# A change to a kernel

A Trainium2 kernel in raw Bass. Each change is traced through the code before it is run; then its result is given, and at the end why.

## The inputs

From the reference program:

~~~python
D_MODEL = 1024
BATCH = 1
SEQ = 256
DEPTH = 1
CHUNK = 64
N_PREV_CHUNKS = 8
BAND = N_PREV_CHUNKS + 1
D_MIX = D_MODEL
HEAD_DIM = 64
ATTN_WIDTH = D_MIX // 2
N_ATTN_HEADS = ATTN_WIDTH // HEAD_DIM
CONV_WIDTH = D_MIX // 4
CONV_K = 3
POOL_WIDTH = D_MIX - ATTN_WIDTH - CONV_WIDTH
POOL_WINDOWS = (2, 4, 8, 16)
N_POOL_GROUPS = len(POOL_WINDOWS)
POOL_GROUP = POOL_WIDTH // N_POOL_GROUPS
REL_CLIP = 128
D_IN = 3 * ATTN_WIDTH + 3 * CONV_WIDTH + POOL_WIDTH
D_FF = 4 * D_MODEL
EPS = 1e-6
NEG_INF = -1e30
DEPTH_2 = 2
MEM_DIM = D_MODEL // 4
MEM_HEADS = MEM_DIM // HEAD_DIM
MEM_LEN = 256
FOX_DIM = D_MODEL - MEM_DIM
FOX_HEADS = FOX_DIM // HEAD_DIM
CONV_DIM = D_MODEL - MEM_DIM
CONV_WIDTH_2 = 31
Q_BLOCK = 128
D_FF_2 = ((8 * D_MODEL // 3 + 127) // 128) * 128
N_EXPERTS = 8
TOP_K = 2
EXPERT_FF = 7 * D_MODEL // 2
EXPERT_BLOCK = 128
N_FOX = (DEPTH_2 + 1) // 2
N_CONV = DEPTH_2 // 2
NEG_INF_2 = -1e30
_drawn_inputs = setup_inputs
def setup_inputs(seed=0):
    out = dict(first_inputs(seed))
    for name, value in second_inputs(seed + 1).items():
        if name != "x":
            out[name + "_2"] = value
    return out
def setup_inputs(seed=0):
    import zlib
    import numpy as np
    out = dict(_drawn_inputs(seed))
    spreads = {}
    factors = {'q_norm_g': 6.065,
     'k_norm_g': 6.351,
     'rel_bias': 5.111,
     'norm_mix_2': 8.0,
     'norm_mem_2': 8.0,
     'norm_ffn_2': 5.003,
     'g_mq_2': 8.0,
     'g_mk_2': 8.0,
     'fox_g_q_2': 8.0,
     'fox_g_k_2': 8.0,
     'conv_b_in_2': 8.0,
     'conv_dw_b_2': 31.204,
     'conv_ln_g_2': 41.022,
     'conv_ln_b_2': 64.0}
    for name, (base, spread) in spreads.items():
        noise = np.random.default_rng([zlib.crc32(name.encode()), seed]).standard_normal(out[name].shape)
        drawn = base * np.exp(spread * noise) if base else spread * noise
        out[name] = __import__('jax').numpy.asarray(drawn.astype(out[name].dtype))
    for name, factor in factors.items():
        out[name] = (out[name] * factor).astype(out[name].dtype)
    return out
~~~

## The kernel

This version passes the check below. Parts that the changes do not touch are left out, as marked.

~~~python
from contextlib import ExitStack
import concourse.bass as bass
from concourse import mybir
F32 = mybir.dt.float32
F32R = mybir.dt.float32r
I32 = mybir.dt.int32
U32 = mybir.dt.uint32
ALU = mybir.AluOpType
ACT = mybir.ActivationFunctionType
AX_X = mybir.AxisListType.X
P = 128
D = 1024
KT = D // P
S = 256
NB = S // P
HD = 64
EPS = 1e-6
GRAN = 2048
NRAW = 6
NSPLIT = 3
REL_HEADS = 8
FOX_HEADS = 12
MEM_HEADS = 4
CONV_K = 3
POOL_WINDOWS = (2, 4, 8, 16)
DW_K = 31
CONV_TILES = 6
PE_TAPS = 16
N_DIAG = 12
N_EXPERTS = 8
EXPERT_FF = 3584
MOE_CHUNKS = EXPERT_FF // 512
MOE_GRANULES = 6 * MOE_CHUNKS
MOE_TSTEPS = 3 + MOE_CHUNKS
AHEAD = 3
PICKG_CHUNK, GATHER_CHUNK = 3, MOE_CHUNKS - 1
NORM1, NORM2, NMEM0, NMIX0, NFFN0, NMEM1, NMIX1, NFFN1 = range(8)
A_STAGES = ("norm1", "mix0", "norm2", "nmix0", "mix1", "nffn0", "nmix1", "mix2", "nffn1")
A_TILES = 12
MEM_CHUNKS = range(2, 6)
GQ0, GK0, GFQ, GFK, GMQ0, GMK0, GMQ1, GMK1 = range(8)
REL_LEN = 2 * 255 + 1
def bcast(ap, n):
    return bass.AP(ap.tensor, ap.offset, [*[list(d) for d in ap.ap], [0, n]])
def a_at(buf, name, kt, n=1):
    i = (A_STAGES.index(name) * KT + kt) % A_TILES
    return buf[:, i:i + n, :]
def plan():
    at, n = {}, dict(g=0, t=0, j=0, h=0)
    kinds = []
    def stage(name, g=0, t="", j=0, h=0):
        at[name] = dict(n)
        n["g"] += g
        n["t"] += len(t)
        kinds.extend(t)
        n["j"] += j
        n["h"] += h
# ... lines 58 to 86 left out
def block_kernel(nc, a, out):
    at, tkinds = plan()
# ... lines 89 to 92 left out
    stream = []
    def rows(w, r0, kts, c0, n):
        return w[r0:r0 + kts * P, c0:c0 + n].rearrange("(t p) n -> p t n", p=P)
    def project(w, c0, n):
        for half in range(2):
            stream.append(([rows(w, half * 512, 4, c0, n)], 4, n))
# ... lines 99 to 106 left out
    FOXW = FOX_HEADS * HD
    FOX_JOBS = [(3 * FOXW, FOX_HEADS)] + [(c * 384, 384) for c in range(6)] + [(3 * FOXW + FOX_HEADS, 256)]
    CONV_JOBS = [(0, 512), (512, 512), (1024, 512), (1536, 256)]
# ... lines 110 to 122 left out
    for c0, n in FOX_JOBS:
# ... lines 124 to 135 left out
    for c0, n in CONV_JOBS:
# ... lines 137 to 139 left out
    NG = len(stream)
# ... lines 141 to 146 left out
    def moe_first(c):
        return 0 if c == 0 else 4 + 6 * (c - 1)
    ctx = ExitStack()
    with ctx:
        def sb(name, shape, dt=F32, stack=ctx):
            return stack.enter_context(nc.sbuf_tensor(name, shape, dt))
        def sem(name):
            return ctx.enter_context(nc.semaphore(name))
# ... lines 155 to 176 left out
        sc = sb("sc", [P, 2, NB, S], stack=mixers)
        pr = sb("pr", [P, 2, NB, S], stack=mixers)
        pT = sb("pT", [P, 2, NB * S], stack=mixers)
        nmax = sb("nmax", [P, 2, NB], stack=mixers)
        psumr = sb("psumr", [P, 4, NB], stack=mixers)
# ... lines 182 to 185 left out
        relT = sb("relT", [P, REL_HEADS, 384], stack=layer)
# ... lines 187 to 201 left out
        decay = sb("decay", [P, FOX_HEADS, S], stack=layer)
# ... lines 203 to 207 left out
        negc = sb("negc", [P, NB, FOX_HEADS], stack=layer)
# ... lines 209 to 265 left out
        bank = [ctx.enter_context(nc.psum_tensor(f"bank{i}", [P, 512], F32)) for i in range(8)]
        rel_rows_dram = nc.dram_tensor("rel_rows_dram", (REL_HEADS, REL_LEN + 1), F32, kind="Internal").ap()
        rel_band_dram = nc.dram_tensor("rel_band_dram", (REL_HEADS, P, 384), F32, kind="Internal").ap()
# ... lines 269 to 281 left out
        s_psum, s_sb, s_max, s_exp = sem("s_psum"), sem("s_sb"), sem("s_max"), sem("s_exp")
# ... lines 283 to 296 left out
        def raw_at(g, n):
            return raw[:, g % NRAW, 0:n]
        def n_el(g):
            return stream[g][1] * stream[g][2] if g < NG else GRAN
        def act_steps(t):
            return sum(k in "ab" for k in tkinds[:t + 1])
        def dve_steps(t):
            return sum(k in "bd" for k in tkinds[:t + 1])
        CHUNK_STEP = {c: c - 1 + (c >= PICKG_CHUNK) + 2 * (c > GATHER_CHUNK) for c in range(1, MOE_CHUNKS + 1)}
        PICKG_STEP, GATHER_STEP = PICKG_CHUNK - 1, GATHER_CHUNK + 1
        TA, TD, TM = act_steps(len(tkinds)), dve_steps(len(tkinds)), len(tkinds)
        def plain_jobs(j):
            return sum(not o for o in is_out_job[:j + 1])
        LOADS = dict(
# ... lines 311 to 323 left out
        HEADS2 = [(None, 6 + h // 2, 6 + h // 2, h % 2 * HD, kvm2, 256 + h * HD, h) for h in range(MEM_HEADS)]
        def keys(kind, b):
            return S if kind is None else (b + 1) * P
        def pt_at(kind, b, kt):
            return (kt * NB + b if kind is None else kt + b) * P
        MQ1, MQ2 = 3 * FOXW + FOX_HEADS, 1536
        memq, memk = qT[:, 6:8, :], kT[:, 6:8, :]
        at_x = dict(norm2=4, ff0=4, nmix0=8, nffn0=12, ff1=12, nmix1=16, nffn1=20, moe=20)
        HM = SM = 2 * FF1_CHUNKS
        def tokens(t):
            return t.rearrange("(b p) d -> p b d", p=P)
# ... lines 335 to 352 left out
            def load(i, k, src, kts):
                g = NG + k
                sp.wait_ge(lo_made, i * MOE_GRANULES + (g - NRAW + 1))
                sp.dma_start(raw_at(g, GRAN).rearrange("p (t n) -> p t n", t=kts),
                             src.rearrange("a (t p) n -> p (a t) n", p=P)).then_inc(raw_in[g % NRAW], 16)
# ... lines 358 to 385 left out
        def _(pool):
# ... lines 387 to 389 left out
            def roots(mean, sums, count, width, done):
                own[0] += 1
                pool.tensor_scalar(mean, sums, 1.0 / count, EPS, ALU.mult, ALU.add).then_inc(pool_own, 1)
                pool.wait_ge(pool_own, own[0])
                pool.tensor_tensor(done, mean, mhalf[:, 0:width], ALU.pow)\
                    .then_inc(rstd_made if count == D else qroot_made, 1)
            def norm(n):
                pool.wait_ge(ss_made, 2 * (n + 1))
                roots(ms[:, n, :], ss[:, n, :], D, NB, rstd[:, n, :])
            def heads_norm(q, nh):
                pool.wait_ge(qss_made, q + 1)
                if q >= 1:
                    pool.wait_ge(qk_made, q)
                roots(qss[:, 1, 0:NB * nh], qss[:, 0, 0:NB * nh], HD, NB * nh, qss[:, 2, 0:NB * nh])
# ... lines 404 to 427 left out
        def _(pe):
            def tstep(t, sources, base=None):
                if base is None:
                    if t >= 2:
                        if tkinds[t - 2] in "bd":
                            pe.wait_ge(t_dve, dve_steps(t - 2))
                        else:
                            pe.wait_ge(t_act, act_steps(t - 2))
                    b = bank[6 + t % 2]
                for k, src in enumerate(sources):
                    mm = pe.transpose(b[:, k * P:(k + 1) * P], src, ident[:])
                mm.then_inc(t_psum, 1)
            def parts3(outs, hi, lo, wh, wl, start, stop):
                for o, h, l in zip(outs, wh, wl):
                    pe.matmul(o, hi, h, start=start, stop=False)
                    pe.matmul(o, hi, l, start=False, stop=False)
                for o, h in zip(outs, wh):
                    mm = pe.matmul(o, lo, h, start=False, stop=stop)
                return mm
            def across(g, n, lhs, kt0, outs, first, last, middle=None):
                slot = g % NSPLIT
                for kk in range(4):
                    if kk == 2 and middle is not None:
                        middle()
                    wh = w_hi[:, slot, kk * n:(kk + 1) * n]
                    wl = w_lo[:, slot, kk * n:(kk + 1) * n]
                    for b, o in enumerate(outs):
                        mm = parts3([o], lhs(0, kt0 + kk, b), lhs(1, kt0 + kk, b), [wh], [wl],
                                    first and kk == 0, last and kk == 3)
                mm.then_inc(w_used, 1)
            def down(g, lhs, kt0, outs, first, last):
                slot = g % NSPLIT
                for kk in range(2):
                    wh = [w_hi[:, slot, kk * D + h * 512:kk * D + (h + 1) * 512] for h in range(2)]
                    wl = [w_lo[:, slot, kk * D + h * 512:kk * D + (h + 1) * 512] for h in range(2)]
                    for b, o in enumerate(outs):
                        mm = parts3(o, lhs(0, kt0 + kk, b), lhs(1, kt0 + kk, b), wh, wl,
                                    first and kk == 0, last and kk == 1)
                mm.then_inc(w_used, 1)
            def a_tile(name):
                return lambda part, kt, b: a_at((a_hi, a_lo)[part], name, kt)[:, 0, b * P:(b + 1) * P]
            def norm_t(name, half, src, made, count):
                pe.wait_ge(made, count)
                for s in (2 * half, 2 * half + 1):
                    tstep(at[name]["t"] + s, [src[:, b, kt * P:(kt + 1) * P] for kt in (2 * s, 2 * s + 1)
                                              for b in range(NB)])
            def x_t(name, half):
                norm_t(name, half, x, x_upd, at_x[name] - 2 + 2 * half)
            def norm_ready(name, half):
                pe.wait_ge(t_dve, dve_steps(at[name]["t"] + 2 * half + 1))
            def job(j, g, n, name, norm, middle):
                outs = [bank[2 * (j % 2) + b][:, 0:n] for b in range(NB)]
                for half in range(2):
                    if norm:
                        norm_ready(name, half)
                    pe.wait_ge(lo_made, g + half + 1)
                    across(g + half, n, a_tile(name), 4 * half, outs, half == 0, half == 1,
                           middle if half == 0 else None)
            def jobs(stage, widths, name, norm=False):
                for k, n in enumerate(widths):
                    j = at[stage]["j"] + k
                    if j >= 2:
                        pe.wait_ge(j_act, plain_jobs(j - 2))
                        pe.wait_ge(j_dve, plain_jobs(j - 2))
                    job(j, at[stage]["g"] + 2 * k, n, name, norm and k == 0, None)
            def out_jobs(stage, mixed, name):
                j, g = at[stage]["j"], at[stage]["g"]
                for k in range(2):
                    pe.wait_ge(j_act, plain_jobs(j + k - 2))
                    pe.wait_ge(j_dve, plain_jobs(j + k - 2))
                    outs = [bank[2 * ((j + k) % 2) + b][:] for b in range(NB)]
                    for half in range(2):
                        if k == 1 and half == 1:
                            x_t(name, 0)
                        pe.wait_ge(lo_made, g + 2 * k + half + 1)
                        across(g + 2 * k + half, 512, a_tile(mixed), 4 * half, outs, half == 0, half == 1)
            def mem_half(g, half, middle=None):
                pe.wait_ge(lo_made, g + 1)
                across(g, 512, lambda part, kt, b: (m_hi, m_lo)[part][:, kt, b * P:(b + 1) * P], 4 * half,
                       [bank[4][:], bank[5][:]], half == 0, half == 1, middle)
            def mem_job(stage, name):
                mem_half(at[stage]["g"], 1, lambda: x_t(name, 0))
                x_t(name, 1)
            def mem_t(t, c, loads):
                if c in MEM_CHUNKS:
                    pe.wait_ge(mem_in, 16 * loads)
                    s = c - MEM_CHUNKS[0]
                    tstep(t, [mem[:, b, kt * P:(kt + 1) * P] for kt in (2 * s, 2 * s + 1) for b in range(NB)])
                    return t + 1
                return t
            def cols_t(t, src, cols):
                tstep(t, [src[:, b, c:c + P] for c in cols for b in range(NB)])
            def heads(first, todo, between=None):
                for i in range(len(todo) + 2):
                    if i < len(todo):
                        h = first + i
                        kind, qt, kt_, r = todo[i][:4]
                        if i >= 2:
                            pe.wait_ge(s_exp, h - 1)
                        for b in range(NB):
                            o = bank[i % 2][:, b * S:b * S + keys(kind, b)]
                            mm = pe.matmul(o, qT[r:r + HD, qt, b * P:(b + 1) * P], kT[r:r + HD, kt_, 0:keys(kind, b)],
                                           start=True, stop=kind is None)
                            if kind is not None:
                                mm = pe.matmul(o[:, b * P:(b + 1) * P], ident_r[:], mask_r[:, kind, b, b * P:(b + 1) * P],
                                               start=False, stop=True)
                        mm.then_inc(s_psum, 1)
                    if 1 <= i <= len(todo):
                        h = first + i - 1
                        kind = todo[i - 1][0]
                        pe.wait_ge(s_exp, h + 1)
                        if i - 1 >= 2:
                            pe.wait_ge(p_sb, h - 1)
                        for b in range(NB):
                            for kt in range(keys(kind, b) // P):
                                at_col = pt_at(kind, b, kt)
                                mm = pe.transpose(bank[2 + (i - 1) % 2][:, at_col:at_col + P],
                                                  pr[:, (i - 1) % 2, b, kt * P:(kt + 1) * P], ident[:])
                        mm.then_inc(p_psum, 1)
                    if i >= 2:
                        h = first + i - 2
                        kind, v, vc = todo[i - 2][0], *todo[i - 2][4:6]
                        pe.wait_ge(p_sb, h + 1)
                        if i - 2 >= 2:
                            pe.wait_ge(o_sb, 2 * (h - 1))
                        for b in range(NB):
                            tiles = keys(kind, b) // P
                            for kt in range(tiles):
                                at_col = pt_at(kind, b, kt)
                                mm = pe.matmul(bank[4 + (i - 2) % 2][:, b * HD:(b + 1) * HD],
                                               pT[:, (i - 2) % 2, at_col:at_col + P],
                                               v[:, kt, vc:vc + HD], start=kt == 0, stop=kt == tiles - 1)
                        mm.then_inc(o_psum, 1)
                    if between is not None:
                        between(i)
            pe.wait_ge(start_in, 32)
            for half in range(2):
                norm_t("norm1", half, x, x_in[half], 16)
            jobs("in0", [512] * 5, "norm1", norm=True)
            t = at["conv0"]["t"]
            pe.wait_ge(j_act, plain_jobs(at["in0"]["j"] + 4))
            pe.wait_ge(j_dve, plain_jobs(at["in0"]["j"] + 4))
            for k in range(4):
                cols_t(t + k, proj0, [1536 + 256 * k, 1536 + 256 * k + P])
            pe.wait_ge(qk_made, 2)
            t = at["qk0"]["t"]
            for k in range(4):
                cols_t(t + k, proj0, [256 * k, 256 * k + P])
            pe.wait_ge(t_act, act_steps(t + 3))
            pe.wait_ge(mask_made, 2)
            heads(at["heads0"]["h"], HEADS0)
            pe.wait_ge(m_made, 1)
            pe.wait_ge(s_exp, at["heads0"]["h"] + REL_HEADS)
            for k in range(2):
                mm = pe.matmul(bank[0][:, k * S:(k + 1) * S], pool_w[:, k, :], mT[:, k, :], start=True, stop=True)
            mm.then_inc(pool_psum, 1)
            pe.wait_ge(o_sb, 2 * (at["heads0"]["h"] + REL_HEADS))
            for k in range(2):
                cols_t(at["mix0"]["t"] + k, mix, [256 * k, 256 * k + P])
            pe.wait_ge(t_dve, dve_steps(at["mix0"]["t"] + 1))
            pe.wait_ge(cp_lo, 2)
            out_jobs("out0", "mix0", "norm2")
            def f_tile(buf):
                return lambda p, kt, b: (f_hi, f_lo)[p][:, buf, kt, b * P:(b + 1) * P]
            accs = [[bank[2 * b + h][:] for h in range(2)] for b in range(NB)]
            g, t = at["ff0"]["g"], at["ff0"]["t"]
            norm_ready("norm2", 0)
            for c in range(FF0_CHUNKS + 1):
                ups = [bank[4 + b][:] for b in range(NB)]
                if c < FF0_CHUNKS:
                    if c >= 1:
                        pe.wait_ge(f_made, 2 * c)
                    pe.wait_ge(lo_made, g + 1)
                    across(g, 512, a_tile("norm2"), 0, ups, True, False, (lambda: x_t("norm2", 1)) if c == 0 else None)
                    g += 1
                t = mem_t(t, c, 1)
# ... lines 604 to 612 left out
                if c < FF0_CHUNKS:
                    pe.wait_ge(lo_made, g + 1)
                    if c == 0:
                        norm_ready("norm2", 1)
                    across(g, 512, a_tile("norm2"), 4, ups, False, True)
                    g += 1
                if c >= 1:
# ... lines 620 to 626 left out
            mem_job("mem0", "nmix0")
            jobs("in1", [n for _, n in FOX_JOBS], "nmix0", norm=True)
            pe.wait_ge(kv_act, 1)
            pe.wait_ge(kv_dve, 1)
# ... lines 631 to 655 left out
            def beside_heads1(i):
                if i == 3:
                    pe.wait_ge(qk_made, 6)
                    cols_t(at["qk1"]["t"] + 6, proj1, [MQ1, MQ1 + P])
                    cols_t(at["qk1"]["t"] + 7, kvm1, [0, P])
                if i == 7:
                    pe.wait_ge(t_act, act_steps(at["qk1"]["t"] + 7))
# ... lines 663 to 712 left out
            def taps(k):
                if k >= 2:
                    pe.wait_ge(dw_acc, k - 1)
                for i in range(PE_TAPS):
                    pe.wait_ge(diag_made, k * PE_TAPS + i + 1)
                    mm = pe.matmul(bank[6 + k % 2][:, 0:S], diag[:, (k * PE_TAPS + i) % N_DIAG, :], glu[:, k, i:i + S],
                                   start=i == 0, stop=i == PE_TAPS - 1)
                    mm.then_inc(tap_used, 1)
                means = {4: (0, 1, 2), 5: (3,)}.get(k, ())
                for done in means:
                    channel_mean(done)
            def channel_mean(k):
                return pe.matmul(bank[0][:, 0:S], onesm[:], dwy[:, k, :], start=k == 0, stop=k == CONV_TILES - 1)
# ... lines 726 to 764 left out
            def xg_tile(part, kt, b):
                return (xg_hi, xg_lo)[part][:, kt, :]
            pe.wait_ge(x_upd, at_x["moe"])
            def gather(k, dst):
                for kk in range(4):
                    kt = 4 * k + kk
                    for b in range(NB):
                        for part in (z_hi, z_lo):
                            mm = pe.matmul(dst[:, kk * P:(kk + 1) * P], part[:, b, kt * P:(kt + 1) * P], pick[:, b, :],
                                           start=b == 0 and part is z_hi, stop=b == NB - 1 and part is z_lo)
                mm.then_inc(t_psum, 1)
            def scatter():
                for b in range(NB):
                    for half in range(2):
                        pe.matmul(bank[2 - 2 * b + half][:], pickgT[:, b * P:(b + 1) * P],
                                  y_sb[:, half * 512:(half + 1) * 512], start=True, stop=True).then_inc(sc_psum, 1)
            pe.wait_ge(zlo_made, NB)
            pe.wait_ge(pick_made, 1)
# ... lines 783 to 788 left out
                def t_free(k):
                    pe.wait_ge(t_dve, i * MOE_TSTEPS + (TD + 2 + k - 1))
                def w_ready(k):
                    pe.wait_ge(lo_made, i * MOE_GRANULES + (NG + k + 1))
                def chunk_t(c):
                    pe.wait_ge(h_made, i * MOE_CHUNKS + (HM + c))
                    t_free(CHUNK_STEP[c])
                    for kt in range(4):
                        mm = pe.transpose(bank[6 + (TM + CHUNK_STEP[c]) % 2][:, kt * P:(kt + 1) * P],
                                          mf_sb[:, (c - 1) % 2, 1, kt * P:(kt + 1) * P], ident[:])
                    mm.then_inc(t_psum, 1)
# ... lines 800 to 846 left out
        def _(act):
# ... lines 848 to 850 left out
            def chained(ins):
                own[0] += 1
                ins.then_inc(act_own, 1)
                act.wait_ge(act_own, own[0])
            def hi(g):
                act.wait_ge(raw_in[g % NRAW], raw_count[g])
                if g >= NSPLIT:
                    act.wait_ge(w_used, g - NSPLIT + 1)
                n = n_el(g)
                act.activation(w_hi[:, g % NSPLIT, 0:n], raw_at(g, n), ACT.Copy).then_inc(hi_made, 1)
            def hi_to(g):
                while done[0] <= min(g, NG + AHEAD - 1):
                    hi(done[0])
                    done[0] += 1
            def gains(n, s):
                return [gcol[:, n, 2 * s + k:2 * s + k + 1] for k in range(2)]
            def t_hi(t, dst, scales=(1.0, 1.0)):
                act.wait_ge(t_psum, t + 1)
                src = bank[6 + t % 2]
                if scales[0] == 1.0:
                    act.activation(dst, src[:].rearrange("p (k s) -> p k s", k=2), ACT.Copy).then_inc(t_act, 1)
                else:
                    act.activation(dst[:, 0, :], src[:, 0:S], ACT.Copy, scale=scales[0])
                    act.activation(dst[:, 1, :], src[:, S:2 * S], ACT.Copy, scale=scales[1]).then_inc(t_act, 1)
            def squares(n, src, scratch):
                if n >= 1:
                    act.wait_ge(ss_made, 2 * n)
                for b in range(NB):
                    act.activation(scratch[:, b, :], src[:, b, :], ACT.Square, accum_out=ss[:, n, b:b + 1])\
                        .then_inc(ss_made, 1)
            def norm_hi(name, n, half):
                for s in (2 * half, 2 * half + 1):
                    t_hi(at[name]["t"] + s, a_at(a_hi, name, 2 * s, 2), gains(n, s))
            def mem_hi(t, c, n):
                if c in MEM_CHUNKS:
                    s = c - MEM_CHUNKS[0]
                    t_hi(t, m_hi[:, 2 * s:2 * s + 2, :], gains(n, s))
                    return t + 1
                return t
            def out_norm(stage, name, n):
                g = at[stage]["g"]
                hi_to(g + 4)
                norm_hi(name, n, 0)
                hi_to(g + 5)
                act.wait_ge(w_used, g + 3)
                norm_hi(name, n, 1)
                squares(n, x, mix)
                if g + 6 < NG:
                    hi_to(g + 6)
            def mem_out(stage, name, n, m, dst):
                g = at[stage]["g"]
                hi_to(g + 2)
                norm_hi(name, n, 0)
                norm_hi(name, n, 1)
                hi_to(g + 3)
                act.wait_ge(w_used, g + 1)
                act.wait_ge(rstd_made, m + 1)
                act.activation(dst, bank[4][:], ACT.Copy, scale=rstd[:, m, 0:1]).then_inc(kv_act, 1)
                squares(n, x, squares_ff)
                act.wait_ge(rstd_made, n + 1)
            def copy_out(j, g_end, dst, n):
                act.wait_ge(w_used, g_end + 1)
                act.activation(dst, bank[2 * (j % 2)][:, 0:dst.shape[-1]], ACT.Copy, scale=rstd[:, n, 0:1]).then_inc(j_act, 1)
            def exps(first, todo, before=None):
                for i in range(len(todo) + 1):
                    if before is not None:
                        before(i)
                    h = first + i
                    if i < len(todo):
                        act.wait_ge(s_max, h + 1)
                        if i >= 2:
                            act.wait_ge(p_psum, h - 1)
                        if i >= 4:
                            act.wait_ge(o_sb, 2 * (h - 3))
                        for b in range(NB):
                            n = keys(todo[i][0], b)
                            src = bank[i % 2][:, b * S:b * S + n] if todo[i][0] is None else sc[:, i % 2, b, 0:n]
                            ins = act.activation(pr[:, i % 2, b, 0:n], src, ACT.Exp, bias=nmax[:, i % 2, b:b + 1],
                                                 accum_out=psumr[:, i % 4, b:b + 1])
                        ins.then_inc(s_exp, 1)
                    if i >= 1:
                        act.wait_ge(p_psum, h)
                        if i - 1 >= 2:
                            act.wait_ge(o_psum, h - 2)
                        n = NB * S if todo[i - 1][0] is None else 3 * P
                        act.activation(pT[:, (i - 1) % 2, 0:n], bank[2 + (i - 1) % 2][:, 0:n], ACT.Copy).then_inc(p_sb, 1)
            def square_heads(src, c0, nh, at_col=0):
                if squared[0] >= 1:
                    act.wait_ge(qss_made, squared[0])
                squared[0] += 1
                act.activation(mix[:, :, at_col:at_col + nh * HD], src[:, :, c0:c0 + nh * HD], ACT.Square).then_inc(sq_made, 1)
            def t_copy(t, dst, gain=None):
                act.wait_ge(t_psum, t + 1)
                src = bank[6 + t % 2][:].rearrange("p (k s) -> p k s", k=2)
                if gain is None:
                    act.activation(dst, src, ACT.Copy).then_inc(t_act, 1)
                else:
                    act.activation(dst, src, ACT.Copy, scale=hcol[:, gain:gain + 1]).then_inc(t_act, 1)
# ... lines 949 to 964 left out
            for k in range(5):
# ... lines 966 to 971 left out
                if k == 2:
                    act.wait_ge(rel_out, 16)
                    act.dma_start(rel_band_dram,
                                  bass.AP(rel_rows_dram.tensor, P - 1, [[REL_LEN + 1, REL_HEADS], [-1, P], [1, 384]]))\
                        .then_inc(rel_band, 16)
                if k == 3:
                    act.wait_ge(rel_band, 16)
                    act.dma_start(relT[:], rel_band_dram.rearrange("h p m -> p h m")).then_inc(rel_back, 16)
                    act.activation(ident_r[:], ident[:], ACT.Copy).then_inc(mask_made, 1)
                    act.wait_ge(const_in, 16 * len(LOADS["const"]))
                    act.activation(mask_r[:], pr[:], ACT.Copy).then_inc(mask_made, 1)
                if k == 1:
                    act.wait_ge(j_act, plain_jobs(at["in0"]["j"] + 1))
                    act.wait_ge(j_dve, plain_jobs(at["in0"]["j"] + 1))
                    square_heads(proj0, 0, REL_HEADS)
                if k == 2:
                    act.wait_ge(qss_made, 1)
# ... lines 989 to 995 left out
            exps(at["heads0"]["h"], HEADS0)
# ... lines 997 to 1031 left out
            for k, (c0, n) in enumerate(FOX_JOBS):
# ... lines 1033 to 1035 left out
                if k == 1:
                    act.wait_ge(lf_x, 1)
                    chained(act.activation(lf[:, 1], lf[:, 1], ACT.Exp, scale=-1.0))
                    act.activation(lf[:, 2], lf[:, 1], ACT.Ln, bias=1.0).then_inc(lf_ln, 1)
                if k == 2:
                    act.wait_ge(j_act, plain_jobs(at["in1"]["j"] + 2))
# ... lines 1042 to 1065 left out
            def beside_heads1(i):
                if i == 5:
                    t_copy(at["qk1"]["t"] + 6, memq[:], GMQ0)
                    t_copy(at["qk1"]["t"] + 7, memk[:], GMK0)
# ... lines 1070 to 1123 left out
            def diagonals(k):
                for i in range(PE_TAPS):
                    n = k * PE_TAPS + i
                    if n >= N_DIAG:
                        act.wait_ge(tap_used, n - N_DIAG + 1)
                    act.activation(diag[:, n % N_DIAG, :], ident[:], ACT.Copy, scale=dw[:, k, i:i + 1]).then_inc(diag_made, 1)
# ... lines 1130 to 1137 left out
            act.wait_ge(var_psum, 1)
            act.activation(stat[:, 1, :], bank[1][:, 0:S], ACT.Sqrt, bias=eps[:]).then_inc(sd_made, 1)
            for k in range(CONV_TILES):
                act.wait_ge(ln_made, k + 1)
# ... lines 1142 to 1157 left out
            act.wait_ge(gap_made, 1)
            act.activation(gate[:, 1, :], gate[:, 0, :], ACT.Exp).then_inc(g_exp, 1)
            def xg_hi_out(k, src):
                act.activation(xg_hi[:, 4 * k:4 * k + 4, :], src[:].rearrange("p (k s) -> p k s", k=4), ACT.Copy)\
                    .then_inc(t_act, 1)
            def y_out():
                act.activation(y_sb[:, 0:512], bank[0][:], ACT.Copy).then_inc(y_act, 1)
# ... lines 1165 to 1170 left out
                def e_hi(k):
                    g = NG + k
                    act.wait_ge(raw_in[g % NRAW], i * (16 * (MOE_GRANULES // NRAW)) + (seen[g % NRAW] + 16 * (1 + (k // NRAW))))
                    act.wait_ge(w_used, i * MOE_GRANULES + (g - NSPLIT + 1))
                    act.activation(w_hi[:, g % NSPLIT, :], raw_at(g, GRAN), ACT.Copy).then_inc(hi_made, 1)
                def step_in(k):
                    act.wait_ge(t_psum, i * MOE_TSTEPS + (TM + 2 + k + 1))
                def chunk_hi(c):
                    step_in(CHUNK_STEP[c])
                    act.activation(mf_hi[:, (c - 1) % 2, :, :],
                                   bank[6 + (TM + CHUNK_STEP[c]) % 2][:].rearrange("p (k s) -> p k s", k=4), ACT.Copy)\
                        .then_inc(t_act, 1)
# ... lines 1183 to 1210 left out
        def _(dve):
            own = [0]
            done = [0]
            def chained(ins):
                own[0] += 1
                ins.then_inc(dve_own, 1)
                dve.wait_ge(dve_own, own[0])
            def lo(g):
                dve.wait_ge(hi_made, g + 1)
                n = n_el(g)
                dve.tensor_tensor(w_lo[:, g % NSPLIT, 0:n], raw_at(g, n), w_hi[:, g % NSPLIT, 0:n].bitcast(F32),
                                  ALU.subtract).then_inc(lo_made, 1)
            def lo_to(g):
                while done[0] <= min(g, NG + AHEAD - 1):
                    lo(done[0])
                    done[0] += 1
            def t_lo(t, dst, hi_part, scales=(1.0, 1.0)):
                dve.wait_ge(t_act, act_steps(t))
                src = bank[6 + t % 2]
                if scales[0] == 1.0:
                    dve.tensor_tensor(dst, src[:].rearrange("p (k s) -> p k s", k=2), hi_part.bitcast(F32),
                                      ALU.subtract).then_inc(t_dve, 1)
                else:
                    for k in range(2):
                        ins = dve.scalar_tensor_tensor(dst[:, k, :], src[:, k * S:(k + 1) * S], scales[k],
                                                       hi_part[:, k, :].bitcast(F32), ALU.mult, ALU.subtract)
                    ins.then_inc(t_dve, 1)
            def gains(n, s):
                return [gcol[:, n, 2 * s + k:2 * s + k + 1] for k in range(2)]
            def norm_lo(name, n, half):
                for s in (2 * half, 2 * half + 1):
                    t_lo(at[name]["t"] + s, a_at(a_lo, name, 2 * s, 2), a_at(a_hi, name, 2 * s, 2), gains(n, s))
            def mem_lo(t, c, n):
                if c in MEM_CHUNKS:
                    s = c - MEM_CHUNKS[0]
                    t_lo(t, m_lo[:, 2 * s:2 * s + 2, :], m_hi[:, 2 * s:2 * s + 2, :], gains(n, s))
                    return t + 1
                return t
            def copy_out(j, g_end, dst, n):
                dve.wait_ge(w_used, g_end + 1)
                dve.tensor_scalar(dst, bank[2 * (j % 2) + 1][:, 0:dst.shape[-1]], rstd[:, n, 1:2], None, ALU.mult)\
                    .then_inc(j_dve, 1)
            def add_out(stage, name, n):
                for k in range(2):
                    j, g_end = at[stage]["j"] + k, at[stage]["g"] + 2 * k + 1
                    lo_to(g_end + (3, 2)[k])
                    dve.wait_ge(w_used, g_end + 1)
                    for b in range(NB):
                        xs = x[:, b, k * 512:(k + 1) * 512]
                        dve.tensor_tensor(xs, xs, bank[2 * (j % 2) + b][:], ALU.add).then_inc(x_upd, 1)
                    norm_lo(name, n, k)
                dve.wait_ge(rstd_made, n + 1)
            def add_acc(stage, name, n, m, dst):
# ... lines 1264 to 1266 left out
                for h in range(2):
                    for b in range(NB):
                        xs = x[:, b, h * 512:(h + 1) * 512]
                        dve.tensor_tensor(xs, xs, bank[2 * b + h][:], ALU.add).then_inc(x_upd, 1)
                norm_lo(name, n, 0)
                norm_lo(name, n, 1)
# ... lines 1273 to 1278 left out
            def sum_heads(q, nh, at_col=0):
                dve.wait_ge(sq_made, q + 1)
                for b in range(NB):
                    ins = dve.tensor_reduce(qss[:, 0, b * nh:(b + 1) * nh],
                                            mix[:, b, at_col:at_col + nh * HD].rearrange("p (h d) -> p h d", d=HD), AX_X, ALU.add)
                ins.then_inc(qss_made, 1)
            def scale_heads(q, src, c0, nh):
                dve.wait_ge(qroot_made, q + 1)
                for b in range(NB):
                    v = src[:, b, c0:c0 + nh * HD].rearrange("p (h d) -> p h d", d=HD)
                    ins = dve.tensor_tensor(v, v, bcast(qss[:, 2, b * nh:(b + 1) * nh], HD), ALU.mult)
                ins.then_inc(qk_made, 1)
            def softmax_sides(first, todo, mixcol, between=None):
                for i in range(len(todo) + 2):
                    if i < len(todo):
                        h = first + i
                        kind, hh = todo[i][0], todo[i][6]
                        dve.wait_ge(s_psum, h + 1)
                        if i >= 2:
                            dve.wait_ge(s_exp, h - 1)
                        src = bank[i % 2][:].rearrange("p (b s) -> p b s", b=NB)
                        if kind == 0:
                            for b in range(NB):
                                c0, n = P * (1 - b), keys(kind, b)
                                ins = dve.tensor_tensor(sc[:, i % 2, b, 0:n], src[:, b, 0:n], relT[:, hh, c0:c0 + n], ALU.add)
                            ins.then_inc(s_sb, 1)
                            dve.wait_ge(s_sb, h + 1)
                            src = sc[:, i % 2, :, :]
                        elif kind == 1:
                            for b in range(NB):
                                n = keys(kind, b)
                                ins = dve.scalar_tensor_tensor(sc[:, i % 2, b, 0:n], src[:, b, 0:n], negc[:, b, hh:hh + 1],
                                                               decay[:, hh, 0:n], ALU.subtract, ALU.add)
                            ins.then_inc(s_sb, 1)
                            dve.wait_ge(s_sb, h + 1)
                            src = sc[:, i % 2, :, :]
                        if kind is None:
                            ins = dve.tensor_reduce(nmax[:, i % 2, :], src, AX_X, ALU.max, negate=True)
                        else:
                            for b in range(NB):
                                ins = dve.tensor_reduce(nmax[:, i % 2, b:b + 1], src[:, b, 0:keys(kind, b)], AX_X, ALU.max,
                                                        negate=True)
                        ins.then_inc(s_max, 1)
                    if i >= 2:
                        h, k = first + i - 2, (i - 2) % 2
                        dve.wait_ge(s_exp, h + 1)
                        chained(dve.reciprocal(rinv[:, (i - 2) % 4, :], psumr[:, (i - 2) % 4, :]))
                        dve.wait_ge(o_psum, h + 1)
                        for b in range(NB):
                            c0 = mixcol + (i - 2) * HD
                            dve.tensor_scalar(mix[:, b, c0:c0 + HD], bank[4 + k][:, b * HD:(b + 1) * HD],
                                              rinv[:, (i - 2) % 4, b:b + 1], None, ALU.mult).then_inc(o_sb, 1)
                    if between is not None:
                        between(i)
            chained(dve.memset(eps[:], EPS))
            dve.memset(zT[:], 0.0)
            chained(dve.memset(uT[:], 0.0))
            norm_lo("norm1", NORM1, 0)
            lo_to(0)
            norm_lo("norm1", NORM1, 1)
            lo_to(2)
            dve.wait_ge(rstd_made, 1)
            for k in range(5):
                g_end = at["in0"]["g"] + 2 * k + 1
# ... lines 1343 to 1352 left out
                if k == 1:
                    sum_heads(0, REL_HEADS)
                if k == 2:
                    scale_heads(0, proj0, 0, REL_HEADS)
                    sum_heads(1, REL_HEADS)
                if k == 3:
                    scale_heads(1, proj0, 512, REL_HEADS)
            dve.wait_ge(rel_back, 16)
            t = at["conv0"]["t"]
            dve.wait_ge(early_in, 16 * (len(LOADS["early"]) + 4))
            dve.wait_ge(t_act, act_steps(t + 3))
            def conv_tap(i):
                if i == 0:
                    chained(dve.tensor_tensor(zT[:, :, CONV_K - 1:], gcT, hiT, ALU.mult))
                for k in range(2):
                    z = zT[:, k, i:i + S]
                    if i == 0:
                        ins = dve.tensor_scalar(yT[:, k, :], z, cw[:, k, 0:1], None, ALU.mult)
                    else:
                        ins = dve.scalar_tensor_tensor(yT[:, k, :], z, cw[:, k, i:i + 1], yT[:, k, :], ALU.mult, ALU.add)
                chained(ins)
                if i == CONV_K - 1:
                    dve.tensor_tensor(yT[:], yT[:], gbT, ALU.mult).then_inc(y_made, 1)
            def pool_window(n):
                w = POOL_WINDOWS[n]
                cur = win[:, n % 2]
                before = uT[:] if n == 0 else win[:, (n - 1) % 2]
                lo_i = w - 1
                chained(dve.tensor_tensor(cur[:, :, lo_i:], before[:, :, lo_i:], before[:, :, lo_i - w // 2:S + 16 - w // 2],
                                          ALU.add))
                k, r = n // 2, (n % 2) * HD
                chained(dve.tensor_tensor(mT[r:r + HD, k, :], cur[r:r + HD, k, 16:], invcnt[r:r + HD, k, :], ALU.mult))
                if n == len(POOL_WINDOWS) - 1:
                    dve.tensor_tensor(mT, mT, uT[:, :, 16:], ALU.subtract).then_inc(m_made, 1)
            def beside_heads0(i):
                if i < CONV_K:
                    conv_tap(i)
                elif i < CONV_K + len(POOL_WINDOWS):
                    pool_window(i - CONV_K)
            softmax_sides(at["heads0"]["h"], HEADS0, 0, beside_heads0)
            lo_to(at["out0"]["g"] + 2)
            dve.wait_ge(cp_hi, 1)
            dve.tensor_tensor(a_at(a_lo, "mix0", 4, 2), yT[:], a_at(a_hi, "mix0", 4, 2).bitcast(F32), ALU.subtract).then_inc(cp_lo, 1)
            dve.wait_ge(cp_hi, 2)
            for k in range(2):
# ... lines 1398 to 1415 left out
            for k, (c0, n) in enumerate(FOX_JOBS):
# ... lines 1417 to 1419 left out
                if k == 0:
# ... lines 1421 to 1425 left out
                    chained(ins)
                    dve.scalar_tensor_tensor(lf[:, 1], lf[:, 0], -1.0, lf[:, 0], ALU.mult, ALU.max).then_inc(lf_x, 1)
                if k == 2:
                    dve.wait_ge(lf_ln, 1)
                    dve.scalar_tensor_tensor(lf[:, 3], lf[:, 0], 0.0, lf[:, 2], ALU.min, ALU.subtract).then_inc(lf_made, 1)
                if k == 3:
                    sum_heads(2, FOX_HEADS)
                if k == 4:
                    dve.wait_ge(lf_hi_made, 1)
                    dve.tensor_tensor(lf_lo[:], lf[:, 3], lf_hi[:].bitcast(F32), ALU.subtract).then_inc(lf_lo_made, 1)
                    scale_heads(2, proj1, 0, FOX_HEADS)
                    sum_heads(3, FOX_HEADS)
# ... lines 1438 to 1442 left out
            dve.wait_ge(c_psum, 1)
            dve.tensor_copy(negc[:], bank[4][:, 0:NB * FOX_HEADS].rearrange("p (b h) -> p b h", b=NB)).then_inc(c_sb, 1)
            dve.wait_ge(dec_sb, FOX_HEADS // 2)
            def beside_heads1(i):
                if i == 0:
                    sum_heads(5, MEM_HEADS, FOXW)
                if i == 1:
                    scale_heads(5, proj1, MQ1, MEM_HEADS)
# ... lines 1451 to 1497 left out
            def add_taps(k):
                return dve.tensor_tensor(dwy[:, k, :], dwy[:, k, :], bank[6 + k % 2][:, 0:S], ALU.add)
# ... lines 1500 to 1520 left out
            for k in range(CONV_TILES):
                dve.tensor_tensor(dwy[:, k, :], dwy[:, k, :], bank[0][:, 0:S], ALU.subtract).then_inc(cent_made, 1)
            lo_to(at["out2"]["g"] + 2)
            t_lo(at["mix2"]["t"], a_at(a_lo, "mix2", 6, 2), a_at(a_hi, "mix2", 6, 2))
# ... lines 1525 to 1529 left out
            for k in range(0, CONV_TILES, 2):
                dve.wait_ge(ln_hi, k // 2 + 1)
                dve.tensor_tensor(a_at(a_lo, "mix2", k, 2), dwq[:, k:k + 2, :], a_at(a_hi, "mix2", k, 2).bitcast(F32),
                                  ALU.subtract).then_inc(ln_lo, 1)
            dve.wait_ge(router_hi_made, 1)
            dve.tensor_tensor(router_lo[:], router[:], router_hi[:].bitcast(F32), ALU.subtract).then_inc(router_lo_made, 1)
            add_out("out2", "nffn1", NFFN1)
            dve.wait_ge(r_psum, 1)
# ... lines 1538 to 1550 left out
            chained(ins)
            dve.tensor_tensor(chosen[:], onehot[:, 0], onehot[:, 1], ALU.add).then_inc(ch_made, 1)
            chained(dve.tensor_tensor(gate[:, 1, :], top[:, :, 1], top[:, :, 0], ALU.subtract))
            dve.tensor_tensor(gate[:, 0, :], gate[:, 1, :], rstd[:, NFFN1, :], ALU.mult).then_inc(gap_made, 1)
            dve.wait_ge(zhi_made, NB)
            for b in range(NB):
                dve.scalar_tensor_tensor(z_lo[:, b, :], zrow[:, b, :], rstd[:, NFFN1, b:b + 1], z_hi[:, b, :].bitcast(F32),
                                         ALU.mult, ALU.subtract).then_inc(zlo_made, 1)
            dve.wait_ge(rk_psum, 1)
            dve.wait_ge(ch_made, 1)
# ... lines 1561 to 1568 left out
            chained(dve.tensor_scalar(count[:, 1:2], count[:, 0:1], -float(P), float(N_EXPERTS), ALU.is_lt, ALU.mult))
            dve.tensor_scalar(n_items[:], count[:, 1:2], float(N_EXPERTS), None, ALU.add).then_inc(items_made, 1)
            lo_to(NG + 2)
            chained(dve.tensor_scalar(rank[:, :, N_EXPERTS:2 * N_EXPERTS], rank[:, :, 0:N_EXPERTS], -float(P), None, ALU.add))
            chained(dve.memset(rank[:, :, 2 * N_EXPERTS:], -1.0))
            dve.wait_ge(pickg_zero, 1)
            def xg_lo_out(k, src):
                dve.tensor_tensor(xg_lo[:, 4 * k:4 * k + 4, :], src[:].rearrange("p (k s) -> p k s", k=4),
                                  xg_hi[:, 4 * k:4 * k + 4, :].bitcast(F32), ALU.subtract).then_inc(t_dve, 1)
            def y_out():
                dve.tensor_copy(y_sb[:, 512:D], bank[1][:]).then_inc(y_dve, 1)
            def add_y(n):
                b, half = n // 2, n % 2
                xs = x[:, b, half * 512:(half + 1) * 512]
                dve.tensor_tensor(xs, xs, bank[2 - 2 * b + half][:], ALU.add).then_inc(x_upd, 1)
            for k in range(2):
                dve.wait_ge(t_act, TA + k + 1)
# ... lines 1586 to 1597 left out
            with dve.Fori(0, items) as i:
                def e_lo(k):
                    g = NG + k
                    dve.wait_ge(hi_made, i * MOE_GRANULES + (g + 1))
                    dve.tensor_tensor(w_lo[:, g % NSPLIT, :], raw_at(g, GRAN), w_hi[:, g % NSPLIT, :].bitcast(F32),
                                      ALU.subtract).then_inc(lo_made, 1)
                def step_hi(k):
                    dve.wait_ge(t_act, i * MOE_TSTEPS + (TA + 2 + k + 1))
                def chunk_lo(c):
                    step_hi(CHUNK_STEP[c])
                    dve.tensor_tensor(mf_lo[:, (c - 1) % 2, :, :],
                                      bank[6 + (TM + CHUNK_STEP[c]) % 2][:].rearrange("p (k s) -> p k s", k=4),
                                      mf_hi[:, (c - 1) % 2, :, :].bitcast(F32), ALU.subtract).then_inc(t_dve, 1)
                k = AHEAD
                for c in range(MOE_CHUNKS + 1):
# ... lines 1613 to 1654 left out
def kernel(**inputs):
# ... lines 1656 to 1659 left out
    def cols(array, tiles):
        r = array.reshape(*array.shape[:-1], tiles, P)
        return np.ascontiguousarray(np.moveaxis(r, -1, 0))
# ... lines 1663 to 1693 left out
    a = {name: nc.dram_tensor(f"in_{name}", array.shape, F32, kind="ExternalInput").ap()
         for name, array in arrays.items()}
    out = nc.dram_tensor("out", (1, S, D), F32, kind="ExternalOutput").ap()
# ... lines 1697 to 1700 left out
~~~

## The check

Each version is built for the chip and then run in the instruction-level simulator with its race detector on. The run must end, and the outputs must be finite and agree with the reference within bounds. A version can fail by a data race, a semaphore race, a deadlock, NaN or inf, wrong values, a read of memory that it has not written, or a refusal by the build. The simulator fills memory that was never written with NaN and refuses most reads of bytes that still belong to an earlier tile. The race detector takes semaphore waits and drains, with what follows from them, as order. Queue order serves between TensorE's matmuls and transposes, except in the row-tile case below; on another engine it does not order a compute instruction's write after an earlier compute instruction's read, whatever the distance. It also counts as data races, when nothing orders them, two engines on one PSUM bank and 32-partition quadrant, reads included; two matmuls from different row tiles of one tiling mode into one bank and quadrant; and two Pool instructions in which different Q7 cores both read or both write the same 16 partitions, the cores being counted from each operand's start partition. A wait on an engine's compute instruction covers its earlier compute instructions. Most reads of SBUF or PSUM bytes last written under another tensor's name are refused, padding included.

## Change 1, to the kernel above

~~~diff
--- before.py
+++ after.py
@@ -523,7 +523,7 @@
                         h = first + i
                         kind, qt, kt_, r = todo[i][:4]
                         if i >= 2:
-                            pe.wait_ge(s_exp, h - 1)
+                            pe.wait_ge(s_exp, NB * (h - 1))
                         for b in range(NB):
                             o = bank[i % 2][:, b * S:b * S + keys(kind, b)]
                             mm = pe.matmul(o, qT[r:r + HD, qt, b * P:(b + 1) * P], kT[r:r + HD, kt_, 0:keys(kind, b)],
@@ -535,10 +535,10 @@
                     if 1 <= i <= len(todo):
                         h = first + i - 1
                         kind = todo[i - 1][0]
-                        pe.wait_ge(s_exp, h + 1)
                         if i - 1 >= 2:
                             pe.wait_ge(p_sb, h - 1)
                         for b in range(NB):
+                            pe.wait_ge(s_exp, NB * h + b + 1)
                             for kt in range(keys(kind, b) // P):
                                 at_col = pt_at(kind, b, kt)
                                 mm = pe.transpose(bank[2 + (i - 1) % 2][:, at_col:at_col + P],
@@ -577,7 +577,7 @@
             pe.wait_ge(mask_made, 2)
             heads(at["heads0"]["h"], HEADS0)
             pe.wait_ge(m_made, 1)
-            pe.wait_ge(s_exp, at["heads0"]["h"] + REL_HEADS)
+            pe.wait_ge(s_exp, NB * (at["heads0"]["h"] + REL_HEADS))
             for k in range(2):
                 mm = pe.matmul(bank[0][:, k * S:(k + 1) * S], pool_w[:, k, :], mT[:, k, :], start=True, stop=True)
             mm.then_inc(pool_psum, 1)
@@ -917,17 +917,16 @@
                         before(i)
                     h = first + i
                     if i < len(todo):
-                        act.wait_ge(s_max, h + 1)
                         if i >= 2:
                             act.wait_ge(p_psum, h - 1)
                         if i >= 4:
                             act.wait_ge(o_sb, 2 * (h - 3))
                         for b in range(NB):
+                            act.wait_ge(s_max, NB * h + b + 1)
                             n = keys(todo[i][0], b)
                             src = bank[i % 2][:, b * S:b * S + n] if todo[i][0] is None else sc[:, i % 2, b, 0:n]
-                            ins = act.activation(pr[:, i % 2, b, 0:n], src, ACT.Exp, bias=nmax[:, i % 2, b:b + 1],
-                                                 accum_out=psumr[:, i % 4, b:b + 1])
-                        ins.then_inc(s_exp, 1)
+                            act.activation(pr[:, i % 2, b, 0:n], src, ACT.Exp, bias=nmax[:, i % 2, b:b + 1],
+                                           accum_out=psumr[:, i % 4, b:b + 1]).then_inc(s_exp, 1)
                     if i >= 1:
                         act.wait_ge(p_psum, h)
                         if i - 1 >= 2:
@@ -1295,33 +1294,28 @@
                         kind, hh = todo[i][0], todo[i][6]
                         dve.wait_ge(s_psum, h + 1)
                         if i >= 2:
-                            dve.wait_ge(s_exp, h - 1)
+                            dve.wait_ge(s_exp, NB * (h - 1))
                         src = bank[i % 2][:].rearrange("p (b s) -> p b s", b=NB)
                         if kind == 0:
                             for b in range(NB):
                                 c0, n = P * (1 - b), keys(kind, b)
-                                ins = dve.tensor_tensor(sc[:, i % 2, b, 0:n], src[:, b, 0:n], relT[:, hh, c0:c0 + n], ALU.add)
-                            ins.then_inc(s_sb, 1)
-                            dve.wait_ge(s_sb, h + 1)
+                                dve.tensor_tensor(sc[:, i % 2, b, 0:n], src[:, b, 0:n], relT[:, hh, c0:c0 + n], ALU.add)\
+                                    .then_inc(s_sb, 1)
                             src = sc[:, i % 2, :, :]
                         elif kind == 1:
                             for b in range(NB):
                                 n = keys(kind, b)
-                                ins = dve.scalar_tensor_tensor(sc[:, i % 2, b, 0:n], src[:, b, 0:n], negc[:, b, hh:hh + 1],
-                                                               decay[:, hh, 0:n], ALU.subtract, ALU.add)
-                            ins.then_inc(s_sb, 1)
-                            dve.wait_ge(s_sb, h + 1)
+                                dve.scalar_tensor_tensor(sc[:, i % 2, b, 0:n], src[:, b, 0:n], negc[:, b, hh:hh + 1],
+                                                         decay[:, hh, 0:n], ALU.subtract, ALU.add).then_inc(s_sb, 1)
                             src = sc[:, i % 2, :, :]
-                        if kind is None:
-                            ins = dve.tensor_reduce(nmax[:, i % 2, :], src, AX_X, ALU.max, negate=True)
-                        else:
-                            for b in range(NB):
-                                ins = dve.tensor_reduce(nmax[:, i % 2, b:b + 1], src[:, b, 0:keys(kind, b)], AX_X, ALU.max,
-                                                        negate=True)
-                        ins.then_inc(s_max, 1)
+                        for b in range(NB):
+                            if kind is not None:
+                                dve.wait_ge(s_sb, NB * h + b + 1)
+                            dve.tensor_reduce(nmax[:, i % 2, b:b + 1], src[:, b, 0:keys(kind, b)], AX_X, ALU.max,
+                                              negate=True).then_inc(s_max, 1)
                     if i >= 2:
                         h, k = first + i - 2, (i - 2) % 2
-                        dve.wait_ge(s_exp, h + 1)
+                        dve.wait_ge(s_exp, NB * (h + 1))
                         chained(dve.reciprocal(rinv[:, (i - 2) % 4, :], psumr[:, (i - 2) % 4, :]))
                         dve.wait_ge(o_psum, h + 1)
                         for b in range(NB):
~~~

### Trace

1. Hunks in order.
 - PE `heads`, score stage: the wait before reusing `bank[i % 2]` goes from `h - 1` to `NB * (h - 1)` on `s_exp`.
 - PE `heads`, transpose stage: one wait for `h + 1` becomes a wait per block, `NB * h + b + 1`, inside the `b` loop (with h = first + i - 1). It touches `pr` and banks 2 and 3.
 - PE after heads0: the wait before `bank[0]` is reused for the pool matmuls becomes `NB * (first + REL_HEADS)`.
 - ACT `exps`: the `s_max` wait moves into the `b` loop as `NB * h + b + 1`, and each Exp increments `s_exp`. It touches `sc` or `bank[i % 2]`, `nmax`, `pr` and `psumr`.
 - DVE `softmax_sides`: `s_sb` and `s_max` now rise once per block, the single two-block reduce for kind `None` becomes two, and the `s_exp` waits are scaled by NB.

2. Counts. NB is 2. For heads0 with first = 0, head 0 takes `s_sb`, `s_max` and `s_exp` to 1 and then 2. Head 1 takes them to 3 and 4, and head 7 ends at 16. The pool wait is 2 * 8 = 16, so it agrees. At i = 2 PE waits `s_exp` >= 2 * (2 - 1) = 2, which means both Exps of head 0. At the last trip, i = 7, it waits for 12, which means both Exps of head 5. Each semaphore is raised by one engine in that engine's order, so no wait can be met by a different increment.
 For kind `None`, `s_sb` was not raised before and is not raised now. The DVE wait on it is guarded by `if kind is not None`. If `None` heads came before a later numbered kind, the absolute count `NB * h + b + 1` would run ahead. The old wait for `h + 1` had that same dependence, and heads0 (the relT heads) and the Fox heads would have to precede the memory heads in h. The order within HEADS1 is not printed; the old formula is equally exact about it, and scaling by NB keeps the relation.

3. Transpose stage on PE. Can the block 0 transpose run before its Exp has written? At i = 1, h = 0, it waits `s_exp` >= 1 and reads `pr[:, 0, 0, ...]`, which Exp b = 0 wrote. Block 1 waits for 2. Meanwhile Exp b = 1 writes `pr[:, 0, 1, ...]`, which are other bytes. The transposes write banks 2 and 3, while Exp reads `sc` or bank 0 or 1. The copy out of bank 2 or 3 by ACT is guarded by the kept `p_sb` wait for `h - 1`. No overlap remains here.

4. Buffers reused on ACT. Writing `pr[:, i % 2]` waits `p_psum` >= h - 1, which is the transposes of head h - 2. `psumr[:, i % 4]` at i = 4, h = 4 waits `o_sb` >= 2, which is both outputs of head 0, and those follow the reciprocal that read it. These lines are unchanged and still stand before the loop.

5. Numbered kinds on DVE, heads0 with kind 0. At i = 0, the block 0 add writes `sc[:, 0, 0, 0:128]` and raises `s_sb` to 1, and the block 1 add raises it to 2. The reduce for block 0 waits for 1, and for block 1 waits for 2. The Trainium skill warns, on its VectorE page, that a read after a write on the same engine needs a semaphore, and those waits supply it.
 Reduce b = 0 raises `s_max` to 1, and ACT then runs Exp on `sc[:, 0, 0, 0:128]` while DVE reduces `sc[:, 0, 1, 0:256]`. Both are SBUF reads. Their `nmax` columns differ, b against b + 1. Could Exp meet DVE on the score bank? Exp takes `sc` for this kind, and both adds that read the bank are finished by the `s_sb` wait before the second reduce. PE rewrites the bank only after the Exps of that head, and Exp b = 1 needs `s_max` from reduce b = 1, which itself waited for the second add. That path is ordered.
 Overwriting `sc` and `nmax` at i = 2 waits `s_exp` >= 2, so the earlier Exps are done, and through `s_max` so are the earlier reduces.
 The Fox kind 1 follows the same pattern with `negc` and `decay`.

6. Reciprocal. At i = 2, h = 0, DVE waits `s_exp` >= 2, so both columns of `psumr[:, 0]` are written. The scaled count holds.

7. Kind `None`. Here there is no `sc`: in `exps`, `src = bank[i % 2][:, b * S:b * S + n] if todo[i][0] is None`, and on DVE `src = bank[i % 2][:].rearrange(...)`. Before the change, one reduce read both blocks out of the bank and only then raised `s_max`, so every DVE read of the bank was over when ACT began. What holds now? Take the first memory head of HEADS2, i = 0, with bank 0.
 - DVE reduce b = 0 reads `bank[0][:, 0:256]` and raises `s_max` to NB * h + 1.
 - DVE reduce b = 1 follows with no wait, because the `s_sb` wait is skipped, and reads `bank[0][:, 256:512]`.
 - ACT's wait for `NB * h + 0 + 1` is met by the first increment, and Exp b = 0 reads `bank[0][:, 0:256]` with `bias=nmax[:, 0, 0:1]`.

8. Is there a line that orders Exp b = 0 against reduce b = 1? DVE does not wait on `s_exp` between the two reduces; its next one is for an earlier head (i >= 2) or for the finished head. ACT waits for `NB * h + 2` only before Exp b = 1, after issuing Exp b = 0. The columns differ, but a bank is 512 fp32 per partition, which is 2 KiB, so both halves lie in one bank, on all 128 partitions and so all four quadrants. The Trainium skill's PSUM page says that ScalarE and VectorE accesses to one bank and quadrant collide even when both are reads at disjoint columns, and the check counts it too. The two reads are left unordered.

9. Is kind `None` really run? `HEADS2 = [(None, 6 + h // 2, ...) ...]` has four such heads, and `keys`, `pt_at` and all three softmax functions carry a branch for it. The calls with HEADS1 and HEADS2 and the contents of HEADS1 are left out, but the HEADS2 list is printed and its heads use the changed functions. Other waits on these semaphores in left-out lines are not guessed at.

10. Operands are legal: a VectorE reduce of PSUM [128, 256] into an SBUF [128, 1] column, and a ScalarE read of PSUM. No allocation grows.

11. Weighing. Numbered kinds are closed by the `s_sb` waits, the counts match, and no wait cycle appears. The memory heads leave ACT's Exp of block 0 and DVE's reduce of block 1 on the same PSUM bank with nothing between them, on every schedule that follows the printed lines. The forecast is that the race detector reports a PSUM bank conflict at the first kind `None` head.

Verdict before the run: it fails with a data race (chance of passing: 4 in 100).

### Result

The version failed with a data race.

~~~text
PsumBankConflict: PSUM bank conflict (core 0): Activation READ(bank0) and the earlier DVE READ(bank0) both use PSUM bank 0, partitions 0-31, and nothing orders them: the earlier instruction is DVE instruction #333 and engine Activation is only synchronized with DVE instructions through #332.
Prior Instruction I-8273 : DVE TensorReduce out=[dt.float32@nmax_set+1:[[4, 128], [1, 1]]] in=[dt.float32@bank0_set+256:[[512, 128], [1, 256]]] op=AluOpType.max axis=AxisListType.X negate=True  update:S[s_max]++1
Current Instruction I-6709 : ACT Activation wait:S[s_max]>=41 out=[dt.float32@pr_set:[[1024, 128], [1, 256]], dt.float32@psumr_set:[[8, 128], [1, 1]]] in=[dt.float32@bank0_set:[[512, 128], [1, 256]], dt.float32@nmax_set:[[4, 128], [1, 1]], 1, 0] func=ActivationFunctionType.Exp  update:S[s_exp]++1
~~~

## Trying a fix

Steps 7 and 8 found it: I-6709 is the Exp of block 0, admitted by `s_max` >= 41 = NB * 20 + 0 + 1, while I-8273 is the reduce of block 1 in bank 0, whose increment makes 42. ACT must wait for 42 on kind `None` heads.

~~~diff
--- before.py
+++ after.py
@@ -923,5 +923,5 @@
                             act.wait_ge(o_sb, 2 * (h - 3))
                         for b in range(NB):
-                            act.wait_ge(s_max, NB * h + b + 1)
+                            act.wait_ge(s_max, NB * h + (NB if todo[i][0] is None else b + 1))
                             n = keys(todo[i][0], b)
                             src = bank[i % 2][:, b * S:b * S + n] if todo[i][0] is None else sc[:, i % 2, b, 0:n]
~~~

On a `None` head both Exps now wait for NB * h + 2, so both reduces of the bank are over first. Numbered kinds keep their wait per block, since their Exps read `sc`. Neither reduce waits for an Exp of its own head, so no cycle arises, and no count changes. What remains is a left-out wait on `s_exp` or `s_max` that might still use the old count, which would be too loose. Chance of passing: 90 in 100.

The patched version passed the check.

The run confirms that the message's pair is ordered once block 0's Exp waits for both maxima, and that no other fault was hidden from this check; the patched version was not run on a chip. The patch cures the fault. On `None` heads it gives up the overlap of the first Exp with the second reduce. The early start stays for numbered kinds, and the transposes keep their wait per block. The risk of a left-out wait on an old count did not show.

## Why change 1 failed

Two engines may not use one PSUM bank and quadrant unordered, even when both only read and the columns are disjoint. The rule stands in the check and on the Trainium skill's PSUM page. Before the change one reduce covered both blocks, and the single increment on it protected the Exps.

A chip would be harmed if the two overlap (not run): the same page reports ScalarE and VectorE reads on one bank raising `PSUM_COLLISION` and returning wrong data.

The trace in hindsight. The forecast was right. Step 8 decided it: it found no line ordering block 0's Exp against block 1's reduce, and placed both halves of the score in one bank.

Step 7 worked the case on HEADS2. The message has h = 20, which equals `REL_HEADS` 8 plus `FOX_HEADS` 12, so the reported head is likely a memory head in HEADS1; that list and its call are left out. Step 11's wording, the first kind `None` head, fits either.

Step 2 left open whether `None` heads come after the numbered kinds. The head number agrees with that order, and the patched version, which keeps the `s_sb` counts, ended and passed. Steps 2 and 9 rested in part on left-out lists.

To carry over. When one reduce over a PSUM bank is split so that each half signals separately, check whether the consumer on another engine reads that same bank in the same quadrants. Disjoint columns do not keep the two reads apart, so the consumer's read must be ordered against the other half's reduce; here the consumer waits for it.
